# A change to a kernel

A Trainium2 kernel in Tile. Each change is traced through the code before it is run; then its result is given, and at the end why.

## The inputs

From the reference program:

~~~python
D_MODEL = 1024
BATCH = 1
SEQ = 1024
DEPTH = 2
CHUNK = 64
SB_HEADS = 8
SB_HEAD_DIM = D_MODEL // 16
SB_WIDTH = SB_HEADS * SB_HEAD_DIM
SB_BLOCK = 128
HG_HEAD_DIM = D_MODEL // 8
HG_HEADS = 4
HG_WIDTH = HG_HEADS * HG_HEAD_DIM
HG_CHUNK = CHUNK // 4
MIX_WIDTH = SB_WIDTH + HG_WIDTH
IN_WIDTH = 3 * SB_WIDTH + 4 * HG_WIDTH
SPLIT_POINTS = (SB_WIDTH, 2 * SB_WIDTH, 3 * SB_WIDTH,
                3 * SB_WIDTH + HG_WIDTH, 3 * SB_WIDTH + 2 * HG_WIDTH,
                3 * SB_WIDTH + 3 * HG_WIDTH)
CONV_WIDTH = 31
D_FF = 4 * D_MODEL
N_AB = (DEPTH + 1) // 2
N_CONV = DEPTH // 2
RMS_EPS = 1e-6
LN_EPS = 1e-5
kernel_name = "hybrid_stickbreak_hgrn2_conformer_trunk"
_first_inputs = setup_inputs
_narrow_inputs = setup_inputs
~~~

The reference program's inputs, by name, type and shape:

~~~text
x: float32 [1, 1024, 1024]
norm_mix_g: float32 [2, 1024]
norm_ffn_g: float32 [2, 1024]
w_in_ab: float32 [1, 1024, 3584]
w_out_ab: float32 [1, 1024, 1024]
hg_lb_logits: float32 [3, 512]
hg_norm_g: float32 [1, 4, 128]
conv_w_glu: float32 [1, 1024, 2048]
conv_b_glu: float32 [1, 2048]
conv_w_dw: float32 [1, 31, 1024]
conv_b_dw: float32 [1, 1024]
conv_ln_g: float32 [1, 1024]
conv_ln_b: float32 [1, 1024]
conv_w_pw: float32 [1, 1024, 1024]
conv_b_pw: float32 [1, 1024]
w_ff1: float32 [2, 1024, 4096]
w_ff2: float32 [2, 4096, 1024]
final_norm_g: float32 [1024]
~~~

## The kernel

This version passes the check below.

~~~python
from contextlib import ExitStack
import concourse.bass as bass
import concourse.tile as tile
from concourse import mybir
from concourse.masks import make_identity
from concourse._compat import with_exitstack
F32 = mybir.dt.float32
F32R = mybir.dt.float32r
BF16 = mybir.dt.bfloat16
AF = mybir.ActivationFunctionType
ALU = mybir.AluOpType
PSUM = bass.MemoryType.PSUM
P = 128
D = 1024
T = 1024
H = 512
KT = D // P
FT = 32
NTAP = 31
HALO = NTAP - 1
STOP = False
PANELS = (
    "v0a qk0a v0b qk0b qk1a qk1b f0a q0a i0a f0b q0b i0b g0a g0b "
    "qk2a qk2b v1a v1b qk3a qk3b f1a f1b q1a q1b i1a i1b g1a g1b "
    "qk4a qk4b v2a v2b qk5a qk5b f2a f2b q2a q2b i2a i2b g2a g2b "
    "qk6a qk6b v3a v3b qk7a qk7b f3a f3b q3a q3b i3a i3b g3a g3b")
A_SPANS = [(4, 5.5, 8), (8, 9.5, 13), (17.5, 19, 22), (22, 23.5, 27), (31.5, 33, 36), (36, 37.5, 41), (46, 47, 51), (51, 53, 53)]
G_SPANS = [(9, 14), (12, 18), (25, 30), (28, 33), (39, 44), (42, 47), (53, 58)]
G31_SPAN = (0, 1)
GF = 8
PRIO = 400
V_MIX, V_FFN, V_LB, V_HGN = 0, 16, 32, 44
V_BGLU, V_DW, V_BDW, V_LNG, V_LNB, V_BPW, V_FIN = 48, 64, 312, 320, 328, 336, 344
NV = 352
@with_exitstack
def kernel_body(
    ctx: ExitStack,
    tc: tile.TileContext,
    xT: bass.AP,
    vecs: bass.AP,
    w_in: bass.AP,
    w_out: bass.AP,
    w_glu: bass.AP,
    w_pw: bass.AP,
    w_ff1: bass.AP,
    w_ff2: bass.AP,
    out: bass.AP,
):
    nc = tc.nc
    PE, ACT, DVE, POOL = nc.tensor, nc.scalar, nc.vector, nc.gpsimd
    const = ctx.enter_context(tc.tile_pool(name="const", bufs=1))
    wp = ctx.enter_context(tc.tile_pool(name="wp", bufs=3))
    up = ctx.enter_context(tc.tile_pool(name="up", bufs=16))
    hx = ctx.enter_context(tc.tile_pool(name="hx", bufs=2 * KT))
    tp = ctx.enter_context(tc.tile_pool(name="tp", bufs=2))
    pm = ctx.enter_context(tc.tile_pool(name="pm", bufs=2, space=PSUM))
    vec = const.tile([P, NV], F32, name="vec")
    nc.scalar.dma_start(vec, vecs)
    ident = const.tile([P, P], F32, name="ident")
    make_identity(nc, ident)
    ones = const.tile([P, P], F32, name="ones")
    DVE.memset(ones, 1.0)
    nhalf = const.tile([P, 4], F32, name="nhalf")
    POOL.memset(nhalf, -0.5)
    o_dram = [tc.dram_tile([P, T], F32, name=f"o_dram{i}") for i in range(KT)]
    def panel(src, n):
        raw = wp.tile([P, KT * P], F32, tag="wraw", name="wraw", bufs=2)
        nc.sync.dma_start(raw[:, :n], src)
        hl = wp.tile([P, 2, KT * P], F32R, tag="whl", name="whl")
        with tc.high_priority(offset=PRIO):
            ACT.activation(hl[:, 0, :n], raw[:, :n], AF.Copy)
            DVE.tensor_tensor(hl[:, 1, :n], raw[:, :n], hl[:, 0, :n].bitcast(F32), ALU.subtract)
        return hl
    def gemm(ps, hl, mov, koff=0, start=True, stop=True):
        n = len(mov)
        for k in range(n):
            c = slice((k + koff) * P, (k + koff + 1) * P)
            hi, lo = mov[k]
            PE.matmul(ps, hl[:, 0, c], hi, start=start and k == 0, stop=False)
            PE.matmul(ps, hl[:, 0, c], lo, start=False, stop=False)
            PE.matmul(ps, hl[:, 1, c], hi, start=False, stop=stop and k == n - 1)
    def stats(pool, tag, src, count, eps, dst):
        ps = pool.tile([P, H], F32, tag=tag, name="st")
        for c in range(4):
            PE.matmul(ps[:, 2 * c:2 * c + 2], src[:, c * P:(c + 1) * P], ones[:, 0:2],
                      start=True, stop=True, skip_group_check=True)
        m = tp.tile([P, 4], F32, tag="st_m", name="st_m")
        DVE.tensor_scalar(m, ps[:, 0:8:2], 1.0 / count, eps, ALU.mult, ALU.add)
        r = tp.tile([P, 4], F32, tag="st_r", name="st_r")
        POOL.tensor_tensor(r, m, nhalf, ALU.pow)
        t = tp.tile([P, 4], F32, tag="st_t", name="st_t")
        DVE.tensor_tensor(t, r, r, ALU.mult)
        DVE.tensor_tensor(t, t, m, ALU.mult)
        DVE.tensor_scalar(t, t, -0.5, 1.5, ALU.mult, ALU.add)
        DVE.tensor_tensor(r, r, t, ALU.mult)
        pb = pool.tile([P, H], F32, tag=tag, name="stb")
        for c in range(4):
            dg = tp.tile([P, P], F32, tag="st_dg", name="st_dg")
            DVE.tensor_scalar(dg, ident, r[:, c:c + 1], None, ALU.mult)
            PE.matmul(pb[:, c * P:(c + 1) * P], ones, dg, start=True, stop=True, skip_group_check=True)
        ACT.activation(dst, pb, AF.Copy)
    def colsum_sq(src, each=None):
        acc = tp.tile([P, H], F32, tag="acc", name="acc", bufs=1)
        for k in range(KT):
            x = src(k)
            if each is not None:
                each(k, x)
            if k == 0:
                ACT.activation(acc, x, AF.Square)
            else:
                sq = tp.tile([P, H], F32, tag="sq", name="sq")
                ACT.activation(sq, x, AF.Square)
                DVE.tensor_tensor(acc, acc, sq, ALU.add)
        return acc
    def split(t, x):
        ACT.activation(t[:, 0], x, AF.Copy)
        DVE.tensor_tensor(t[:, 1], x, t[:, 0].bitcast(F32), ALU.subtract)
    def utile(name):
        return up.tile([P, 2, H], F32R, tag="u", name=name)
    def parts(ts):
        return [(t[:, 0], t[:, 1]) for t in ts]
    def htile(name):
        return hx.tile([P, H], F32, tag="hx", name=name)
    def scaled(src, gcol, r):
        us = []
        for k in range(KT):
            t = tp.tile([P, H], F32, tag="sq", name="un")
            DVE.scalar_tensor_tensor(t, src(k), vec[:, gcol + k:gcol + k + 1], r, ALU.mult, ALU.mult)
            us.append(utile("u"))
            split(us[k], t)
        return parts(us)
    s1 = ctx.enter_context(ExitStack())
    wk = s1.enter_context(tc.tile_pool(name="wk", bufs=1))
    pz = s1.enter_context(tc.tile_pool(name="pz", bufs=2, space=PSUM))
    xs = [[htile("xk") for _ in range(KT)] for _ in range(2)]
    for hf in range(2):
        for k in range(KT):
            nc.sync.dma_start(xs[hf][k], xT[:, k, hf * H:(hf + 1) * H])
    us = []
    for k in range(KT):
        us.append(utile("u"))
        g = vec[:, V_MIX + k:V_MIX + k + 1]
        with tc.high_priority(offset=PRIO):
            ACT.activation(us[k][:, 0], xs[0][k], AF.Copy, scale=g)
            DVE.scalar_tensor_tensor(us[k][:, 1], xs[0][k], g, us[k][:, 0].bitcast(F32), ALU.mult, ALU.subtract)
    u0 = [parts(us), None]
    rm0 = wk.tile([P, H], F32, name="rm0")
    stats(pz, "tr", colsum_sq(lambda k: xs[0][k]), D, 1e-6, rm0)
    rm1 = wk.tile([P, H], F32, tag="ot", name="rm1", bufs=2)
    stats(pz, "tr", colsum_sq(lambda k: xs[1][k]), D, 1e-6, rm1)
    u0[1] = scaled(lambda k: xs[1][k], V_MIX, rm1)
    lg = vec[:, V_LB:V_LB + 12].rearrange("p (r h) -> p r h", r=3)
    lb = const.tile([P, 4], F32, name="lb")
    lbc = const.tile([P, 4], F32, name="lbc")
    mx = wk.tile([P, 4], F32, name="lbmx")
    ex = wk.tile([P, 3, 4], F32, name="lbex")
    DVE.tensor_tensor(mx, lg[:, 0], lg[:, 1], ALU.max)
    DVE.tensor_tensor(mx, mx, lg[:, 2], ALU.max)
    for r in range(3):
        DVE.tensor_tensor(ex[:, r], lg[:, r], mx, ALU.subtract)
    ACT.activation(ex, ex, AF.Exp)
    DVE.tensor_tensor(mx, ex[:, 0], ex[:, 1], ALU.add)
    DVE.tensor_tensor(mx, mx, ex[:, 2], ALU.add)
    DVE.reciprocal(mx, mx)
    DVE.tensor_tensor(lb, ex[:, 0], mx, ALU.mult)
    DVE.tensor_scalar(lbc, lb, -1.0, 1.0, ALU.mult, ALU.add)
    identb = wk.tile([P, P], BF16, name="identb")
    DVE.tensor_copy(identb, ident)
    negm = wk.tile([P, P], BF16, name="negm")
    POOL.memset(negm, 0.0)
    POOL.affine_select(negm, negm, pattern=[[-1, P]], compare_op=ALU.is_gt, fill=-1e30,
                       base=0, channel_multiplier=1)
    cmask = wk.tile([P, P], F32, name="cmask")
    POOL.memset(cmask, 1.0)
    POOL.affine_select(cmask, cmask, pattern=[[1, P]], compare_op=ALU.is_ge, fill=0.0,
                       base=0, channel_multiplier=-1)
    cm = cmask.rearrange("p (b s) -> p b s", s=32)
    POOL.affine_select(cm, cm, pattern=[[-32, 4], [0, 32]], compare_op=ALU.is_ge,
                       fill=0.0, base=0, channel_multiplier=1)
    N_QK, N_V, N_F, N_Q, N_I, N_G = 0, 8, 12, 16, 20, 24
    wl = {}
    def w_panel(n):
        if n not in wl:
            wl[n] = panel(w_in[n], D)
        return wl[n]
    def proj(n, hf, turn=False):
        ps = pm.tile([P, H], F32, tag="mm", name="mm")
        gemm(ps, w_panel(n), u0[hf])
        if hf and not turn:
            return ps
        raw = wk.tile([P, H], F32, tag="raw", name="raw", bufs=2)
        with tc.high_priority(offset=PRIO):
            if hf:
                ACT.activation(raw, ps, AF.Copy)
            else:
                DVE.tensor_tensor(raw, ps, rm0, ALU.mult)
            if turn:
                for c in range(4):
                    PE.transpose(ps[:, c * P:(c + 1) * P], raw[:, c * P:(c + 1) * P], ident)
                return ps.rearrange("p (c f) -> p c f", c=4)
        return raw
    kl = wk.tile([P, T], F32R, name="kl")
    qs, kd, vn, vh = {}, {}, {}, {}
    def v_proj(pr, hf):
        if hf == 0:
            vn[pr] = wk.tile([P, KT, P], F32, tag="vn", name="vn")
        pt = proj(N_V + pr, hf, turn=True)
        with tc.high_priority(offset=PRIO):
            ACT.activation(vn[pr][:, 4 * hf:4 * hf + 4], pt, AF.Copy)
    def qk_proj(hd, hf):
        if hf == 0:
            kd[hd] = wk.tile([P, T], F32R, tag="kd", name="kd", bufs=2)
        qs[hd, hf] = wk.tile([P, H], F32R, tag="qs", name="qs", bufs=3)
        a, b = (slice(0, 64), slice(64, 128)) if hd % 2 == 0 else (slice(64, 128), slice(0, 64))
        tk = slice(hf * H, (hf + 1) * H)
        ps = proj(N_QK + hd, hf)
        with tc.high_priority(offset=PRIO):
            ACT.activation(kd[hd][b, tk], ps[b], AF.Copy)
            ACT.activation(qs[hd, hf][a], ps[a], AF.Copy)
            DVE.tensor_tensor(kl[a, tk], ps[b], kd[hd][b, tk].bitcast(F32), ALU.subtract)
            DVE.tensor_tensor(qs[hd, hf][b], ps[a], qs[hd, hf][a].bitcast(F32), ALU.subtract)
        nc.gpsimd.dma_start(kd[hd][a, tk], kd[hd][b, tk])
    def v_split(hd, hf):
        h = hd % 2
        t = wk.tile([P, 4, P], F32R, tag=f"vh{hf}", name="vh", bufs=2 - hf)
        hi, lo = t[:, :, 64 * h:64 * h + 64], t[:, :, 64 - 64 * h:128 - 64 * h]
        src = vn[hd // 2][:, 4 * hf:4 * hf + 4, 64 * h:64 * h + 64]
        ACT.activation(hi, src, AF.Copy)
        DVE.tensor_tensor(lo, src, hi.bitcast(F32), ALU.subtract)
        vh[hd, hf] = t
    def attn(hd, hf):
        rows = slice(0, 64) if hd % 2 == 0 else slice(64, 128)
        other = slice(64, 128) if hd % 2 == 0 else slice(0, 64)
        live = {}
        def weights(i):
            nk = (i + 1) * P
            be = wk.tile([P, T], F32, tag="be", name="be", bufs=3)
            ke = wk.tile([P, T], F32, tag="ke", name="ke", bufs=2)
            q = slice((i % 4) * P, (i % 4 + 1) * P)
            for c0 in range(0, nk, H):
                w = min(H, nk - c0)
                z = pz.tile([P, H], F32, tag="z", name="z")
                PE.matmul(z[:, :w], qs[hd, hf][:, q], kd[hd][:, c0:c0 + w], start=True, stop=False)
                if c0 + w == nk:
                    PE.matmul(z[:, w - P:w], identb, negm, start=False, stop=False, skip_group_check=True)
                PE.matmul(z[:, :w], qs[hd, hf][rows, q], kl[rows, c0:c0 + w], start=False, stop=True)
                ACT.activation(ke[:, c0:c0 + w], z[:, :w], AF.Sigmoid, scale=-0.125)
                ACT.activation(be[:, c0:c0 + w], z[:, :w], AF.Sigmoid, scale=0.125)
            kr = ke[:, 0:nk][:, ::-1]
            DVE.tensor_tensor_scan(kr, kr, kr, 1.0, ALU.mult, ALU.min)
            DVE.tensor_tensor(be[:, 0:nk - 1], be[:, 0:nk - 1], ke[:, 1:nk], ALU.mult)
            live[i] = be
        def apply(g, nb, b0):
            qo = g * 256
            i0 = 4 * hf + 2 * g
            pt = pz.tile([P, H], F32, tag="tr", name="wtr")
            pairs = [(0, 0), (0, 1), (1, 0), (1, 1)]
            last = b0 == nb - 2
            if last:
                pairs.remove((1, 0))
            for x, (b, i) in enumerate(pairs):
                PE.transpose(pt[:, x * P:(x + 1) * P],
                             live[i0 + i][:, (b0 + b) * P:(b0 + b + 1) * P], ident)
            n = len(pairs) * P
            wt = wk.tile([P, 2, H], F32R, tag="wt", name="wt", bufs=2)
            ACT.activation(wt[:, 0, :n], pt[:, :n], AF.Copy)
            DVE.tensor_tensor(wt[:, 1, :n], pt[:, :n], wt[:, 0, :n].bitcast(F32), ALU.subtract)
            def mul(b, part, start, stop):
                o = P if last and b == 1 else 0
                PE.matmul(live["av"][:, qo + o:qo + 256], vh[hd, (b0 + b) // 4][:, (b0 + b) % 4, :],
                          wt[:, part, b * 256:b * 256 + 256 - o],
                          start=start, stop=stop, skip_group_check=not (start or stop))
            mul(0, 0, last, False)
            mul(1, 0, False, False)
            mul(1, 1, False, False)
            mul(0, 1, False, b0 == 0)
        def begin():
            if hf == 0:
                v_split(hd, 0)
                v_split(hd, 1)
            live["av"] = pz.tile([P, H], F32, tag="av", name="av")
        def end():
            ot = wk.tile([P, H], F32, tag="ot", name="ot", bufs=2)
            ACT.activation(ot[rows], live["av"][other], AF.Copy)
            DVE.tensor_tensor(ot[rows], live["av"][rows], ot[rows], ALU.add)
            nc.scalar.dma_start(o_dram[hd // 2][rows, hf * H:(hf + 1) * H], ot[rows])
        steps = [begin]
        for g in range(2):
            i0 = 4 * hf + 2 * g
            steps += [lambda i=i0: weights(i), lambda i=i0 + 1: weights(i)]
            steps += [lambda g=g, nb=i0 + 2, b0=b0: apply(g, nb, b0) for b0 in range(i0, -1, -2)]
        return steps + [end]
    two = lambda t: t.rearrange("p (b two) -> p b two", two=2)
    bc = lambda t, n, s: t.unsqueeze(2).broadcast_to([P, n, s])
    hin, carry = {}, {}
    def hg_proj(hd, what, hf):
        n = {"f": N_F, "q": N_Q, "i": N_I, "g": N_G}[what] + hd
        src = proj(n, hf, turn=what == "i")
        t = htile("h" + what)
        with tc.high_priority(offset=PRIO):
            if what == "f":
                ACT.activation(t, src, AF.Sigmoid)
                DVE.tensor_scalar(t, t, lbc[:, hd:hd + 1], lb[:, hd:hd + 1], ALU.mult, ALU.add)
            elif what == "q":
                ACT.activation(t, src, AF.Copy)
            elif what == "i":
                t = t.rearrange("p (c v) -> p c v", c=4)
                ACT.activation(t, src, AF.Copy)
            elif what == "g":
                ACT.activation(t, src, AF.Sigmoid)
                DVE.tensor_tensor(t, t, src, ALU.mult)
        hin[hd, what, hf] = t
    def hg(hd, hf, dst):
        L = {}
        def gates():
            ff, qd = hin[hd, "f", hf], hin[hd, "q", hf]
            pp = htile("hp")
            b16 = lambda t: t.rearrange("p (b s) -> p b s", s=16)
            POOL.memset(pp, 0.0)
            DVE.tensor_copy(b16(pp)[:, :, 0], b16(ff)[:, :, 0])
            DVE.memset(b16(ff)[:, :, 0], 0.0)
            DVE.tensor_tensor_scan(pp, ff, pp, 1.0, ALU.mult, ALU.add)
            tot = wk.tile([P, 32], F32, tag="tot", name="tot")
            DVE.tensor_copy(tot, b16(pp)[:, :, 15])
            DVE.tensor_tensor(qd, qd, pp, ALU.mult)
            DVE.tensor_copy(b16(ff)[:, :, 0], b16(pp)[:, :, 0])
            DVE.tensor_scalar(ff, ff, -1.0, 1.0, ALU.mult, ALU.add)
            DVE.reciprocal(pp, pp)
            L["rtot"] = wk.tile([P, 16], F32, tag="rtot", name="rtot")
            DVE.tensor_copy(L["rtot"], b16(pp)[:, 0::2, 15])
            DVE.tensor_tensor(ff, ff, pp, ALU.mult)
            L["tots"] = [tot]
            for lv in range(3):
                n = 16 >> lv
                x = wk.tile([P, n], F32, tag=f"tot{n}", name="tots")
                DVE.tensor_tensor(x, two(L["tots"][-1])[:, :, 0], two(L["tots"][-1])[:, :, 1], ALU.mult)
                L["tots"].append(x)
        def scores():
            ff, qd = hin[hd, "f", hf], hin[hd, "q", hf]
            z = pz.tile([P, 4, P], F32, tag="z", name="zs")
            for c in range(4):
                cc = slice(c * P, (c + 1) * P)
                PE.matmul(z[:, c], ff[:, cc], qd[:, cc], start=True, stop=True, skip_group_check=True)
            return z
        def level0():
            ff, qd, tot = hin[hd, "f", hf], hin[hd, "q", hf], L["tots"][0]
            b32 = lambda t: t.rearrange("p (b two s) -> p b two s", two=2, s=16)
            DVE.tensor_tensor(b32(qd)[:, :, 0], b32(qd)[:, :, 0], bc(L["rtot"], 16, 16), ALU.mult)
            DVE.tensor_tensor(b32(ff)[:, :, 0], b32(ff)[:, :, 0], bc(two(tot)[:, :, 0], 16, 16), ALU.mult)
            L["sT"] = tp.tile([P, H], F32, tag="acc", name="sT", bufs=1).rearrange("p (c q) -> p c q", c=4)
            z = scores()
            DVE.tensor_tensor(L["sT"], z, cmask.unsqueeze(1).broadcast_to([P, 4, P]), ALU.mult)
            w32 = lambda t: t.rearrange("p (b s) -> p b s", s=32)
            DVE.tensor_tensor(w32(qd), w32(qd), bc(two(tot)[:, :, 0], 16, 32), ALU.mult)
            DVE.tensor_tensor(w32(ff), w32(ff), bc(two(tot)[:, :, 1], 16, 32), ALU.mult)
        def level(lv):
            ff, qd, sT = hin[hd, "f", hf], hin[hd, "q", hf], L["sT"]
            s = 16 << lv
            z = scores()
            for b in range(0, P, 2 * s):
                ACT.activation(sT[b:b + s, :, b + s:b + 2 * s], z[b:b + s, :, b + s:b + 2 * s], AF.Copy)
            nb = H // (2 * s)
            qv = qd.rearrange("p (b two s) -> p b two s", two=2, s=s)
            kv = ff.rearrange("p (b two s) -> p b two s", two=2, s=s)
            tv = two(L["tots"][lv])
            DVE.tensor_tensor(qv[:, :, 1], qv[:, :, 1], bc(tv[:, :, 0], nb, s), ALU.mult)
            DVE.tensor_tensor(kv[:, :, 0], kv[:, :, 0], bc(tv[:, :, 1], nb, s), ALU.mult)
        def state():
            ff, iv = hin[hd, "f", hf], hin[hd, "i", hf]
            pt = pz.tile([P, 4, P], F32, tag="tr", name="ktr")
            for c in range(4):
                PE.transpose(pt[:, c], ff[:, c * P:(c + 1) * P], ident)
            kn = wk.tile([P, H], F32, tag="kn", name="kn").rearrange("p (c d) -> p c d", c=4)
            ACT.activation(kn, pt, AF.Copy)
            n = 4 if hf == 0 else 3
            kv = pz.tile([P, 4, P], F32, tag="tr", name="kv")
            for c in range(n):
                PE.matmul(kv[:, c], kn[:, c], iv[:, c], start=True, stop=True, skip_group_check=True)
            before = [carry.get(hd)]
            st = tp.tile([P, H], F32, tag="sq", name="state").rearrange("p (c v) -> p c v", c=4)
            for c in range(n):
                if c == 3:
                    carry[hd] = new = wk.tile([P, P], F32, tag="carry", name="carry")
                else:
                    new = st[:, c]
                if before[-1] is None:
                    DVE.tensor_copy(new, kv[:, c])
                else:
                    DVE.scalar_tensor_tensor(new, before[-1], L["tots"][3][:, c:c + 1], kv[:, c],
                                             ALU.mult, ALU.add)
                before.append(new)
            L["before"] = before
        def output():
            qd, iv, before = hin[hd, "q", hf], hin[hd, "i", hf], L["before"]
            av = pz.tile([P, 4, P], F32, tag="av", name="ho")
            for c in range(4):
                PE.matmul(av[:, c], iv[:, c], L["sT"][:, c], start=True, stop=before[c] is None)
                if before[c] is not None:
                    PE.matmul(av[:, c], before[c], qd[:, c * P:(c + 1) * P], start=False, stop=True)
            L["av"] = av.rearrange("p c q -> p (c q)")
            sq = tp.tile([P, H], F32, tag="sq", name="hsq")
            ACT.activation(sq, L["av"], AF.Square)
            L["rh"] = wk.tile([P, H], F32, tag="ot", name="hrh", bufs=2)
            stats(pz, "tr", sq, P, 1e-6, L["rh"])
        def finish():
            rh = L["rh"]
            DVE.scalar_tensor_tensor(rh, L["av"], vec[:, V_HGN + hd:V_HGN + hd + 1], rh, ALU.mult, ALU.mult)
            DVE.tensor_tensor(rh, rh, hin[hd, "g", hf], ALU.mult)
            dst(rh)
        return [gates, level0, lambda: level(1), lambda: level(2), state, output, finish]
    def spread(*spans):
        todo = [(a + (b - a) * (i + 0.5) / len(x), j, i) for j, (x, a, b) in enumerate(spans)
                for i in range(len(x))]
        for _, j, i in sorted(todo):
            spans[j][0][i]()
    ht = [[None] * KT, [None] * KT]
    def hs(hf):
        return lambda k: ht[hf][k]
    def o_out(k, hf):
        def put(t):
            nc.scalar.dma_start(o_dram[k][:, hf * H:(hf + 1) * H], t)
        return put
    def load_o(hf, ks):
        us = {}
        for k in ks:
            raw = wp.tile([P, KT * P], F32, tag="wraw", name="oraw", bufs=2)
            nc.scalar.dma_start(raw[:, :H], o_dram[k][:, hf * H:(hf + 1) * H])
            us[k] = utile("ou")
            split(us[k], raw[:, :H])
        return us
    def project(w, u, hf, bias=None):
        for n in range(KT):
            hl = panel(w[n], D)
            ps = pm.tile([P, H], F32, tag="mm", name="mm")
            gemm(ps, hl, u)
            d = hs(hf)(n)
            with tc.high_priority(offset=PRIO):
                if bias is None:
                    DVE.tensor_tensor(d, d, ps, ALU.add)
                else:
                    DVE.scalar_tensor_tensor(d, ps, vec[:, bias + n:bias + n + 1], d, ALU.add, ALU.add)
    def load_x(hf):
        for n in range(KT):
            ht[hf][n] = htile("ht")
            nc.scalar.dma_start(ht[hf][n], xT[:, n, hf * H:(hf + 1) * H])
    panels = []
    for name in PANELS.split():
        f, n, hf = name[:-2], int(name[-2]), "ab".index(name[-1])
        if f == "v":
            panels.append(lambda n=n, hf=hf: v_proj(n, hf))
        elif f == "qk":
            panels.append(lambda n=n, hf=hf: qk_proj(n, hf))
        else:
            panels.append(lambda f=f, n=n, hf=hf: hg_proj(n, f, hf))
    spans = [(panels, 0, len(panels))]
    for hd, (a, b, c) in enumerate(A_SPANS):
        spans += [(attn(hd, 0), a, b)] + ([(attn(hd, 1), b, c)] if hd < 7 else [])
    for n, (a, b) in enumerate(G_SPANS):
        spans.append((hg(n // 2, n % 2, o_out(4 + n // 2, n % 2)), a, b))
    spread(*spans)
    ou = []
    for hf in range(2):
        us = load_o(hf, (4, 5, 6, 0, 1, 2))
        if hf:
            us[7] = utile("ou")
            spread((attn(7, 1), 0, 1), (hg(3, 1, lambda x: split(us[7], x)), *G31_SPAN))
        load_x(hf)
        us.update(load_o(hf, (3,) if hf else (7, 3)))
        ou.append(parts([us[k] for k in range(KT)]))
        if hf == 0:
            project(w_out, ou[0], 0)
    s1.close()
    tq = ctx.enter_context(tc.tile_pool(name="tq", bufs=2))
    hid_p = ctx.enter_context(tc.tile_pool(name="hid", bufs=9))
    cv = ctx.enter_context(tc.tile_pool(name="cv", bufs=1))
    pm2 = ctx.enter_context(tc.tile_pool(name="pm2", bufs=1, space=PSUM))
    def mm():
        return pm2.tile([P, H], F32, tag="mm2", name="mm2", bufs=4)
    def rt():
        return tq.tile([P, H], F32, tag="rbc", name="rbc", bufs=2)
    def norm(hf, gcol):
        r = rt()
        stats(pm2, "st", colsum_sq(hs(hf)), D, 1e-6, r)
        return scaled(hs(hf), gcol, r)
    def mlp_norm(layer, hf):
        return norm(hf, V_FFN + 8 * layer)
    def mlp(layer, hf, u):
        for f0 in range(0, FT, GF):
            hid = []
            for f in range(f0, f0 + GF):
                hl = panel(w_ff1[layer, f], D)
                ps = mm()
                gemm(ps, hl, u)
                with tc.high_priority(offset=PRIO):
                    t = tq.tile([P, H], F32, tag="relu", name="relu")
                    ACT.activation(t, ps, AF.Relu)
                    hh = hid_p.tile([P, 2, H], F32R, tag="hid", name="hid")
                    ACT.activation(hh[:, 0], t, AF.Square)
                    s = tq.tile([P, H], F32, tag="sqr", name="sqr")
                    ACT.activation(s, t, AF.Square)
                    DVE.tensor_tensor(hh[:, 1], s, hh[:, 0].bitcast(F32), ALU.subtract)
                hid.append(hh)
                yield
            for n in range(KT):
                hl = panel(w_ff2[layer, n, :, f0 * P:(f0 + GF) * P], GF * P)
                ps = mm()
                gemm(ps, hl, parts(hid))
                d = hs(hf)(n)
                with tc.high_priority(offset=PRIO):
                    DVE.tensor_tensor(d, d, ps, ALU.add)
                yield
    halo = cv.tile([P, KT, HALO], F32, name="halo")
    def glu(hf, u, c):
        hl = panel(w_glu[KT + c], D)
        pg = pm.tile([P, H], F32, tag="mm", name="pg")
        gemm(pg, hl, u)
        hl = panel(w_glu[c], D)
        pa = pm.tile([P, H], F32, tag="mm", name="pa")
        gemm(pa, hl, u)
        a = cv.tile([P, HALO + H], F32, tag="ay", name="a", bufs=9)
        tg = tq.tile([P, H], F32, tag="tg", name="tg", bufs=1)
        with tc.high_priority(offset=PRIO):
            ACT.activation(tg, pg, AF.Sigmoid, bias=vec[:, V_BGLU + KT + c:V_BGLU + KT + c + 1])
            DVE.scalar_tensor_tensor(a[:, HALO:], pa, vec[:, V_BGLU + c:V_BGLU + c + 1], tg, ALU.add, ALU.mult)
            if hf == 0:
                POOL.memset(a[:, :HALO], 0.0)
                POOL.tensor_copy(halo[:, c], a[:, H:H + HALO])
            else:
                POOL.tensor_copy(a[:, :HALO], halo[:, c])
        return a
    def conv(a, c):
        y = cv.tile([P, HALO + H], F32, tag="ay", name="y", bufs=9)
        y = y[:, :H]
        w = lambda j: vec[:, V_DW + c * NTAP + j:V_DW + c * NTAP + j + 1]
        DVE.tensor_scalar(y, a[:, 0:H], w(0), vec[:, V_BDW + c:V_BDW + c + 1], ALU.mult, ALU.add)
        for j in range(1, NTAP):
            DVE.scalar_tensor_tensor(y, a[:, j:j + H], w(j), y, ALU.mult, ALU.add)
        return y
    def ln_silu(ys):
        acc = tp.tile([P, H], F32, tag="acc", name="lacc", bufs=1)
        DVE.tensor_tensor(acc, ys[0], ys[1], ALU.add)
        for c in range(2, KT):
            DVE.tensor_tensor(acc, acc, ys[c], ALU.add)
        ps = pm2.tile([P, H], F32, tag="st", name="mean")
        PE.matmul(ps, ones, acc, start=True, stop=True)
        mu = tp.tile([P, H], F32, tag="sq", name="mu")
        ACT.activation(mu, ps, AF.Copy, scale=1.0 / D)
        for c in range(KT):
            DVE.tensor_tensor(ys[c], ys[c], mu, ALU.subtract)
        r = rt()
        stats(pm2, "st", colsum_sq(lambda c: ys[c]), D, 1e-5, r)
        res = []
        for c in range(KT):
            DVE.tensor_tensor(ys[c], ys[c], r, ALU.mult)
            DVE.tensor_scalar(ys[c], ys[c], vec[:, V_LNG + c:V_LNG + c + 1],
                              vec[:, V_LNB + c:V_LNB + c + 1], ALU.mult, ALU.add)
            sg = tp.tile([P, H], F32, tag="sq", name="sg")
            ACT.activation(sg, ys[c], AF.Sigmoid)
            DVE.tensor_tensor(sg, ys[c], sg, ALU.mult)
            res.append(utile("cu"))
            split(res[c], sg)
        return parts(res)
    def pw(cu, hf):
        project(w_pw, cu, hf, V_BPW)
    def final(hf):
        r = rt()
        src = hs(hf)
        stats(pm2, "st", colsum_sq(src), D, 1e-6, r)
        for k in range(KT):
            o = tq.tile([P, H], F32, tag="sqr", name="fo")
            DVE.scalar_tensor_tensor(o, src(k), vec[:, V_FIN + k:V_FIN + k + 1], r, ALU.mult, ALU.mult)
            nc.scalar.dma_start(out[:, k, hf * H:(hf + 1) * H], o)
    def steps(gen, n=None):
        for _ in range(n if n is not None else 1000):
            if next(gen, gen) is gen:
                break
    def glu_conv(hf, u, gen, skip):
        ys = []
        for c in range(KT):
            a = glu(hf, u, c)
            ys.append(conv(a, c))
            if c >= skip:
                steps(gen, 4)
        steps(gen, 4 * skip)
        return ys
    ua = mlp_norm(0, 0)
    project(w_out, ou[1], 1)
    if STOP:
        return
    m = mlp(0, 0, ua)
    steps(m, 16)
    ub = mlp_norm(0, 1)
    steps(m)
    ug = norm(0, V_MIX + 8)
    m = mlp(0, 1, ub)
    steps(m, 8)
    ys = glu_conv(0, ug, m, 0)
    cu = ln_silu(ys)
    steps(m)
    ug = norm(1, V_MIX + 8)
    pw(cu, 0)
    ua = mlp_norm(1, 0)
    m = mlp(1, 0, ua)
    ys = glu_conv(1, ug, m, 3)
    cu = ln_silu(ys)
    steps(m, 24)
    pw(cu, 1)
    ub = mlp_norm(1, 1)
    steps(m)
    final(0)
    m = mlp(1, 1, ub)
    steps(m)
    final(1)
def _panels(w):
    import numpy as np
    k, n = w.shape
    return np.ascontiguousarray(w.reshape(k // P, P, n // P, P).transpose(2, 1, 0, 3).reshape(n // P, P, k))
def _cols(v):
    import numpy as np
    return np.ascontiguousarray(v.reshape(-1, P).T)
def layout(inputs):
    import numpy as np
    a = {k: np.asarray(v) for k, v in inputs.items()}
    cols = []
    for hd in range(8):
        qk = [np.arange(64) + 64 * hd, np.arange(64) + 512 + 64 * hd]
        cols += qk if hd % 2 == 0 else qk[::-1]
    cols = np.concatenate(cols + [np.arange(512) + c for c in (1024, 2048, 1536, 2560, 3072)])
    dw = a["conv_w_dw"][0].T.reshape(KT, P, NTAP).transpose(1, 0, 2).reshape(P, KT * NTAP)
    vecs = np.concatenate([
        _cols(a["norm_mix_g"]), _cols(a["norm_ffn_g"]), _cols(a["hg_lb_logits"]), _cols(a["hg_norm_g"]),
        _cols(a["conv_b_glu"]), dw, _cols(a["conv_b_dw"]), _cols(a["conv_ln_g"]), _cols(a["conv_ln_b"]),
        _cols(a["conv_b_pw"]), _cols(a["final_norm_g"])], axis=1)
    return {
        "xT": np.ascontiguousarray(a["x"][0].T.reshape(KT, P, T).transpose(1, 0, 2)),
        "vecs": np.ascontiguousarray(vecs),
        "w_in": _panels(a["w_in_ab"][0][:, cols]),
        "w_out": _panels(a["w_out_ab"][0]),
        "w_glu": _panels(a["conv_w_glu"][0]),
        "w_pw": _panels(a["conv_w_pw"][0]),
        "w_ff1": np.stack([_panels(w) for w in a["w_ff1"]]),
        "w_ff2": np.stack([_panels(w) for w in a["w_ff2"]]),
    }
def kernel(**inputs):
    import numpy as np
    import concourse.bacc as _bacc
    import concourse.tile as _tile
    from concourse import mybir as _mybir
    from concourse.bass_utils import run_bass_kernel_spmd as _run
    nc = _bacc.Bacc("TRN2", target_bir_lowering=False, num_devices=1)
    arrays = layout(inputs)
    args = [nc.dram_tensor(k, v.shape, _mybir.dt.from_np(v.dtype), kind="ExternalInput").ap()
            for k, v in arrays.items()]
    args.append(nc.dram_tensor("outT", (P, KT, T), F32, kind="ExternalOutput").ap())
    with _tile.TileContext(nc) as tc:
        kernel_body(tc, *args)
    r = _run(nc, [arrays], core_ids=[0])
    got = r.results[0]["outT"]
    return np.ascontiguousarray(got.transpose(2, 1, 0).reshape(1, T, D))
~~~

## The check

Each version is built for the chip and then run in the instruction-level simulator with its race detector on. The run must end, and the outputs must be finite and agree with the reference within bounds. A version can fail by a data race, a semaphore race, a deadlock, NaN or inf, wrong values, a read of memory that it has not written, or a refusal by the build. The simulator fills memory that was never written with NaN and refuses most reads of bytes that still belong to an earlier tile. Tile gives a tile its slot at its first write; tiles of one tag take their slots in the order in which the code first writes them, while other ready work may be reordered; a deadlock over slots is found when the kernel is built.

## Change 1, to the kernel above

~~~diff
--- before.py
+++ after.py
@@ -19,14 +19,14 @@
 NTAP = 31
 HALO = NTAP - 1
 STOP = False
-PANELS = (
+TOKENS = (
     "v0a qk0a v0b qk0b qk1a qk1b f0a q0a i0a f0b q0b i0b g0a g0b "
     "qk2a qk2b v1a v1b qk3a qk3b f1a f1b q1a q1b i1a i1b g1a g1b "
     "qk4a qk4b v2a v2b qk5a qk5b f2a f2b q2a q2b i2a i2b g2a g2b "
-    "qk6a qk6b v3a v3b qk7a qk7b f3a f3b q3a q3b i3a i3b g3a g3b")
-A_SPANS = [(4, 5.5, 8), (8, 9.5, 13), (17.5, 19, 22), (22, 23.5, 27), (31.5, 33, 36), (36, 37.5, 41), (46, 47, 51), (51, 53, 53)]
-G_SPANS = [(9, 14), (12, 18), (25, 30), (28, 33), (39, 44), (42, 47), (53, 58)]
-G31_SPAN = (0, 1)
+    "qk6a v3a qk7a f3a q3a i3a g3a qk6b v3b qk7b L "
+    "f3b q3b i3b g3b o0 o1 o2 o3 o4 o5 o6 o7 N " + 16 * "m " )
+A_SPANS = [(4, 5.5, 5.5, 8), (8, 9.5, 9.5, 13), (17.5, 19, 19, 22), (22, 23.5, 23.5, 27), (31.5, 33, 33, 36), (36, 37.5, 37.5, 41), (44, 46, 51, 64), (46, 50, 64, 78)]
+G_SPANS = [(9, 14), (12, 18), (25, 30), (28, 33), (39, 44), (42, 47), (48, 52), (58, 74)]
 GF = 8
 PRIO = 400
 V_MIX, V_FFN, V_LB, V_HGN = 0, 16, 32, 44
@@ -144,7 +144,7 @@
             ACT.activation(us[k][:, 0], xs[0][k], AF.Copy, scale=g)
             DVE.scalar_tensor_tensor(us[k][:, 1], xs[0][k], g, us[k][:, 0].bitcast(F32), ALU.mult, ALU.subtract)
     u0 = [parts(us), None]
-    rm0 = wk.tile([P, H], F32, name="rm0")
+    rm0 = wk.tile([P, H], F32, tag="rm0", name="rm0")
     stats(pz, "tr", colsum_sq(lambda k: xs[0][k]), D, 1e-6, rm0)
     rm1 = wk.tile([P, H], F32, tag="ot", name="rm1", bufs=2)
     stats(pz, "tr", colsum_sq(lambda k: xs[1][k]), D, 1e-6, rm1)
@@ -178,11 +178,17 @@
     POOL.affine_select(cm, cm, pattern=[[-32, 4], [0, 32]], compare_op=ALU.is_ge,
                        fill=0.0, base=0, channel_multiplier=1)
     N_QK, N_V, N_F, N_Q, N_I, N_G = 0, 8, 12, 16, 20, 24
-    wl = {}
+    wl = []
+    done = set()
     def w_panel(n):
-        if n not in wl:
-            wl[n] = panel(w_in[n], D)
-        return wl[n]
+        for m, hl in wl:
+            if m == n:
+                return hl
+        hl = panel(w_in[n], D)
+        wl.append((n, hl))
+        if len(wl) > 2:
+            wl.pop(0)
+        return hl
     def proj(n, hf, turn=False):
         ps = pm.tile([P, H], F32, tag="mm", name="mm")
         gemm(ps, w_panel(n), u0[hf])
@@ -275,14 +281,13 @@
             mul(1, 1, False, False)
             mul(0, 1, False, b0 == 0)
         def begin():
-            if hf == 0:
-                v_split(hd, 0)
-                v_split(hd, 1)
+            v_split(hd, hf)
             live["av"] = pz.tile([P, H], F32, tag="av", name="av")
         def end():
             ot = wk.tile([P, H], F32, tag="ot", name="ot", bufs=2)
             ACT.activation(ot[rows], live["av"][other], AF.Copy)
             DVE.tensor_tensor(ot[rows], live["av"][rows], ot[rows], ALU.add)
+            done.add((hd // 2, hf, hd % 2))
             nc.scalar.dma_start(o_dram[hd // 2][rows, hf * H:(hf + 1) * H], ot[rows])
         steps = [begin]
         for g in range(2):
@@ -418,18 +423,20 @@
         return lambda k: ht[hf][k]
     def o_out(k, hf):
         def put(t):
+            done.add((k, hf))
             nc.scalar.dma_start(o_dram[k][:, hf * H:(hf + 1) * H], t)
         return put
     def load_o(hf, ks):
         us = {}
+        assert len([d for d in done if d[1] == hf]) == 12, (hf, done)
         for k in ks:
             raw = wp.tile([P, KT * P], F32, tag="wraw", name="oraw", bufs=2)
             nc.scalar.dma_start(raw[:, :H], o_dram[k][:, hf * H:(hf + 1) * H])
             us[k] = utile("ou")
             split(us[k], raw[:, :H])
         return us
-    def project(w, u, hf, bias=None):
-        for n in range(KT):
+    def project(w, u, hf, bias=None, ns=range(KT)):
+        for n in ns:
             hl = panel(w[n], D)
             ps = pm.tile([P, H], F32, tag="mm", name="mm")
             gemm(ps, hl, u)
@@ -443,45 +450,21 @@
         for n in range(KT):
             ht[hf][n] = htile("ht")
             nc.scalar.dma_start(ht[hf][n], xT[:, n, hf * H:(hf + 1) * H])
-    panels = []
-    for name in PANELS.split():
-        f, n, hf = name[:-2], int(name[-2]), "ab".index(name[-1])
-        if f == "v":
-            panels.append(lambda n=n, hf=hf: v_proj(n, hf))
-        elif f == "qk":
-            panels.append(lambda n=n, hf=hf: qk_proj(n, hf))
+    late = []
+    def mm():
+        return late[3].tile([P, H], F32, tag="mm2", name="mm2", bufs=4) if late else \
+            pm.tile([P, H], F32, tag="mm", name="mm")
+    def norm(hf, gcol):
+        acc = colsum_sq(hs(hf))
+        if late:
+            r = rt()
+            stats(late[3], "st", acc, D, 1e-6, r)
         else:
-            panels.append(lambda f=f, n=n, hf=hf: hg_proj(n, f, hf))
-    spans = [(panels, 0, len(panels))]
-    for hd, (a, b, c) in enumerate(A_SPANS):
-        spans += [(attn(hd, 0), a, b)] + ([(attn(hd, 1), b, c)] if hd < 7 else [])
-    for n, (a, b) in enumerate(G_SPANS):
-        spans.append((hg(n // 2, n % 2, o_out(4 + n // 2, n % 2)), a, b))
-    spread(*spans)
-    ou = []
-    for hf in range(2):
-        us = load_o(hf, (4, 5, 6, 0, 1, 2))
-        if hf:
-            us[7] = utile("ou")
-            spread((attn(7, 1), 0, 1), (hg(3, 1, lambda x: split(us[7], x)), *G31_SPAN))
-        load_x(hf)
-        us.update(load_o(hf, (3,) if hf else (7, 3)))
-        ou.append(parts([us[k] for k in range(KT)]))
-        if hf == 0:
-            project(w_out, ou[0], 0)
-    s1.close()
-    tq = ctx.enter_context(tc.tile_pool(name="tq", bufs=2))
-    hid_p = ctx.enter_context(tc.tile_pool(name="hid", bufs=9))
-    cv = ctx.enter_context(tc.tile_pool(name="cv", bufs=1))
-    pm2 = ctx.enter_context(tc.tile_pool(name="pm2", bufs=1, space=PSUM))
-    def mm():
-        return pm2.tile([P, H], F32, tag="mm2", name="mm2", bufs=4)
+            r = wk.tile([P, H], F32, tag="rm0", name="rbc0")
+            stats(pz, "tr", acc, D, 1e-6, r)
+        return scaled(hs(hf), gcol, r)
     def rt():
-        return tq.tile([P, H], F32, tag="rbc", name="rbc", bufs=2)
-    def norm(hf, gcol):
-        r = rt()
-        stats(pm2, "st", colsum_sq(hs(hf)), D, 1e-6, r)
-        return scaled(hs(hf), gcol, r)
+        return late[0].tile([P, H], F32, tag="rbc", name="rbc", bufs=2)
     def mlp_norm(layer, hf):
         return norm(hf, V_FFN + 8 * layer)
     def mlp(layer, hf, u):
@@ -492,11 +475,16 @@
                 ps = mm()
                 gemm(ps, hl, u)
                 with tc.high_priority(offset=PRIO):
-                    t = tq.tile([P, H], F32, tag="relu", name="relu")
+                    if late:
+                        t = late[0].tile([P, H], F32, tag="relu", name="relu")
+                        hh = late[1].tile([P, 2, H], F32R, tag="hid", name="hid")
+                        s = late[0].tile([P, H], F32, tag="sqr", name="sqr")
+                    else:
+                        t = wk.tile([P, H], F32, tag="raw", name="relu", bufs=2)
+                        hh = utile("hid")
+                        s = wk.tile([P, H], F32, tag="raw", name="sqr", bufs=2)
                     ACT.activation(t, ps, AF.Relu)
-                    hh = hid_p.tile([P, 2, H], F32R, tag="hid", name="hid")
                     ACT.activation(hh[:, 0], t, AF.Square)
-                    s = tq.tile([P, H], F32, tag="sqr", name="sqr")
                     ACT.activation(s, t, AF.Square)
                     DVE.tensor_tensor(hh[:, 1], s, hh[:, 0].bitcast(F32), ALU.subtract)
                 hid.append(hh)
@@ -509,6 +497,43 @@
                 with tc.high_priority(offset=PRIO):
                     DVE.tensor_tensor(d, d, ps, ALU.add)
                 yield
+    ou = {}
+    ms = []
+    def load_ou(hf):
+        ou[hf] = load_o(hf, (4, 5, 6, 0, 1, 2, 7, 3))
+        ou[hf] = parts([ou[hf][k] for k in range(KT)])
+    def first_norm():
+        ms.append(mlp(0, 0, mlp_norm(0, 0)))
+    gemms = []
+    for name in TOKENS.split():
+        if name == "L":
+            gemms.append(lambda: (load_x(0), load_ou(0)))
+        elif name == "N":
+            gemms.append(first_norm)
+        elif name == "m":
+            gemms.append(lambda: next(ms[0]))
+        elif name[0] == "o":
+            gemms.append(lambda n=int(name[1]): project(w_out, ou[0], 0, ns=[n]))
+        else:
+            f, n, hf = name[:-2], int(name[-2]), "ab".index(name[-1])
+            if f == "v":
+                gemms.append(lambda n=n, hf=hf: v_proj(n, hf))
+            elif f == "qk":
+                gemms.append(lambda n=n, hf=hf: qk_proj(n, hf))
+            else:
+                gemms.append(lambda f=f, n=n, hf=hf: hg_proj(n, f, hf))
+    spans = [(gemms, 0, len(gemms))]
+    for hd, (a, b, c, d) in enumerate(A_SPANS):
+        spans += [(attn(hd, 0), a, b), (attn(hd, 1), c, d)]
+    for n, (a, b) in enumerate(G_SPANS):
+        spans.append((hg(n // 2, n % 2, o_out(4 + n // 2, n % 2)), a, b))
+    spread(*spans)
+    s1.close()
+    tq = ctx.enter_context(tc.tile_pool(name="tq", bufs=2))
+    hid_p = ctx.enter_context(tc.tile_pool(name="hid", bufs=9))
+    cv = ctx.enter_context(tc.tile_pool(name="cv", bufs=1))
+    pm2 = ctx.enter_context(tc.tile_pool(name="pm2", bufs=1, space=PSUM))
+    late += [tq, hid_p, cv, pm2]
     halo = cv.tile([P, KT, HALO], F32, name="halo")
     def glu(hf, u, c):
         hl = panel(w_glu[KT + c], D)
@@ -583,11 +608,13 @@
                 steps(gen, 4)
         steps(gen, 4 * skip)
         return ys
-    ua = mlp_norm(0, 0)
+    m = ms[0]
+    load_x(1)
+    load_ou(1)
+    steps(m, 16)
     project(w_out, ou[1], 1)
     if STOP:
         return
-    m = mlp(0, 0, ua)
     steps(m, 16)
     ub = mlp_norm(0, 1)
     steps(m)
~~~

### Trace

1. Hunks in order.
 - `PANELS` becomes `TOKENS`, with late b-half projections, `L`, `o0..o7`, `N` and 16 `m`. `A_SPANS` gets four numbers per head, `G_SPANS` eight entries.
 - `rm0` gets a tag in `wk`.
 - `wl` becomes a two-entry list (tag `whl`, 3 slots).
 - `begin` runs `v_split(hd, hf)` for its own half only (tags `vh0`, `vh1`, `vn`).
 - `done` and an assert are added, and `project` takes `ns`.
 - `mm`, `norm`, `mlp` are moved up with pre-`late` variants on `pm`, `pz` "tr", `wk` "raw"/"rm0" and `up`.
 - The spread now holds layer-0 half-0 out-projection, norm and 16 MLP steps. The tail runs `load_x(1)`, `load_ou(1)`, `steps(m, 16)`.

2. Token times. Lines 1 to 3 hold 14 tokens each, 0 to 41. Then qk6a 42, v3a 43, qk7a 44, f3a..g3a 45..48, qk6b 49, v3b 50, qk7b 51, `L` 52, f3b..g3b 53..56, o0..o7 57..64, `N` 65, m 66..81. There are 82 items, and item i runs at i + 0.5.

3. Does `w_panel` return the right panel? f0a, q0a, i0a leave [q0, i0], so f0b misses, reloads `w_in[n]` and leaves [i0, f0]; q0b and i0b also reload. Matches are by `m == n`, so only cost changes. At most two cached tiles plus one new one are live, within 3 slots. Closed.

4. Assert in `load_o`. For hf 0, attn(6,0) ends before 46, attn(7,0) before 50, and hg(3,0) finishes at 48 + 4*6.5/7 = 51.71, before `L` at 52.5. Eight triples plus four pairs is 12. For hf 1 everything ends by 78. It holds.

5. Attention operands. `kd` has 2 slots: kd[6] at 42.5 and kd[7] at 44.5, with head 5's last use before 41. attn(6,0) reads columns below 512 only, which qk6a wrote. attn(6,1) begins at 51.5, after qk6b (49.5) and v3b (50.5). `vh0` holds heads 6 and 7 in its two slots; `vh1` of head 6 is done before 64 and head 7's starts at 64.5. vn[2] is last read at about 37.6, before v3a at 43.5. `kl` rows differ by head parity. Closed.

6. `up`, 16 slots. `L` takes u0[0]'s eight (last reader g3a; later projections read u0[1]). `N` takes u0[1]'s eight after g3b. `hid` takes ou[0]'s eight after o7. The 16 `m` finish eight ff1 and eight ff2 steps, so `load_ou(1)` can take the hid slots. `hx` at `L`: 8 `ht`, then f, q, i, g and `hp`, 13 of 16. Closed.

7. `tp` tags used by `N`. `norm` calls `colsum_sq`, which writes `acc = tp.tile([P, H], F32, tag="acc", name="acc", bufs=1)`. The same single slot is used by `L["sT"] = tp.tile([P, H], F32, tag="acc", name="sT", bufs=1)` in `level0`. Can `N` fall within an `sT` lifetime?
 hg(3,1) has span (58, 74) and seven steps: gates 59.14, level0 61.43, level(1) 63.71, level(2) 66.0, state 68.29, output 70.57, finish 72.86. `N` is at 65.5. So `sT` is written at 61.43 and last read in `output` at 70.57, `PE.matmul(av[:, c], iv[:, c], L["sT"][:, c], ...)`. The norm's `acc` is first written in between.

8. Does that only delay the norm, since other ready work may move ahead? `acc` must wait until the output matmuls have read `sT`. The question is whether those matmuls can run without anything behind `acc`.
 - `output` writes `ho`, tag "av" of `pz`. The earlier first write on that tag is attn(7,1)'s `live["av"]`, made by its first `apply`. That attention has 13 steps over 64..78; `apply` is step 3, at 64 + 14*3.5/13 = 67.77, before 70.57. By tag order `ho` is written after it.
 - That `apply` needs `wt`, copied from `pt`, a tile of tag "tr" (67.77). The norm's `stats(pz, "tr", acc, ...)` made its `st` and `stb` tiles on "tr" at 65.5, so their first writes come before that `pt`.
 - The first write of `st` is a matmul whose stationary operand is `src`, which is `acc`.
 The chain closes: `acc` waits for `sT`'s release, that for `output`, that for attn(7,1)'s `av`, that for `pt`, that for `st`, that for `acc`.

9. A second arm, independent of "av". `state` takes `ktr` and `kv` on "tr" (68.29), also after the norm's `st`. Its `st` tile uses tag "sq" with two slots, behind seven `sq` tiles of `colsum_sq`; the third of these needs the first released by `DVE.tensor_tensor(acc, acc, sq, ALU.add)`, which needs `acc`. `before[1]` comes from `state`, and `output` multiplies with it. So `output` is blocked this way too.

10. Did the earlier version meet this? There hg(3,1) ran in its own spread with attn(7,1), and `mlp_norm(0, 0)` came after `s1.close()`. No `colsum_sq` fell between a `level0` and its `output`; the initial ones precede all hg steps. The overlap is new.

11. Remaining places. `raw` serves `relu` then `sqr`, 2 slots, each read within one step. `rm0` as `rbc0`: the old tile's last reader is g3a, so the slot is free. PSUM stays at 2 banks in `pm` plus three tags of two in `pz`, eight in all; `pm2` opens after `s1.close()`. hg(3,1)'s `ho` and attn(7,1)'s `av` fit two slots. The new operations keep the engines they had, and no GpSimd operand lies in PSUM.

12. Weighing. The one fault found is the circular slot wait on tag "acc": the norm at 65.5 lies between `level0` at 61.43 and `output` at 70.57. It rests on the code order of first writes on "acc", "av", "tr" and "sq", so no reordering of other work frees it. The forecast is a deadlock over slots, found while the kernel is built, before any values exist.

Verdict before the run: it deadlocks (chance of passing: 4 in 100).

### Result

The version deadlocked.

~~~text
DeadlockException: Deadlock detected!
Tile ht_5924 (needed by I-5925, InstDMACopy from kernel.py::452) is waiting for a slot of tag 'hx' of pool 'hx' (bufs=16); all of that tag's slots are held by hf_4524, hg_4665, hi_4621, hq_4572, ht_4423, ht_4425, ht_4427, ht_4429, ht_4431, ht_4433, ht_4435, ht_4437, ht_5916, ht_5918, ht_5920, ht_5922.
Tile sq_5061 (needed by I-5062, InstActivation from kernel.py::112) is waiting for a slot of tag 'sq' (without tag= or offset=, a tile's tag is its name) of pool 'tp' (bufs=2); all of that tag's slots are held by sq_5055, sq_5058.
Tile acc_5053 (needed by I-5054, InstActivation from kernel.py::109) is waiting for a slot of tag 'acc' (without tag= or offset=, a tile's tag is its name) of pool 'tp' (bufs=1); all of that tag's slots are held by sT_4879.
Tile whl_5334 (needed by I-5335, InstActivation from kernel.py::71) is waiting for a slot of tag 'whl' (without tag= or offset=, a tile's tag is its name) of pool 'wp' (bufs=3); all of that tag's slots are held by whl_5170, whl_5222, whl_5285.
Tile wraw_5473 (needed by I-5474, InstDMACopy from kernel.py::68) is waiting for a slot of tag 'wraw' (without tag= or offset=, a tile's tag is its name) of pool 'wp' (bufs=2); all of that tag's slots are held by wraw_5332, wraw_5381.
Tile be_5510 (needed by I-5516, InstActivation from kernel.py::254) is waiting for a slot of tag 'be' (without tag= or offset=, a tile's tag is its name) of pool 'wk' (bufs=3); all of that tag's slots are held by be_5145, be_5205, be_5458.
If the tiles on a line above must be live at the same time, raise bufs= for their tag or give some of them another tag.
  line 682, in kernel: with _tile.TileContext(nc) as tc:
~~~

## Trying a fix

Steps 7 to 9 found it: acc_5053 is the norm's tile, sT_4879 holds the one "acc" slot, and sq_5061 waits behind sq_5055 and sq_5058. A repair must keep `N` outside `level0` to `output`; moving hg(3,1) later keeps its overlap with the MLP.

~~~diff
--- before.py
+++ after.py
@@ -27,5 +27,5 @@
     "f3b q3b i3b g3b o0 o1 o2 o3 o4 o5 o6 o7 N " + 16 * "m " )
 A_SPANS = [(4, 5.5, 5.5, 8), (8, 9.5, 9.5, 13), (17.5, 19, 19, 22), (22, 23.5, 23.5, 27), (31.5, 33, 33, 36), (36, 37.5, 37.5, 41), (44, 46, 51, 64), (46, 50, 64, 78)]
-G_SPANS = [(9, 14), (12, 18), (25, 30), (28, 33), (39, 44), (42, 47), (48, 52), (58, 74)]
+G_SPANS = [(9, 14), (12, 18), (25, 30), (28, 33), (39, 44), (42, 47), (48, 52), (65, 78)]
 GF = 8
 PRIO = 400
~~~

Span (65, 78) puts `gates` at 65.93, `level0` at 67.79, `output` at 75.21 and `finish` at 77.07, all after `N` at 65.5, so "acc" and "sq" are free for the norm. The four inputs keep their `hx` slots longer, yet 13 of 16 suffice until `load_x(1)`. "av" and "ot" hold two live tiles at most. The remaining risk is a second fault in the moved MLP or the tail that the deadlock hid. Chance of passing: 86 in 100.

The patched version passed the check.

The pass confirms that moving `hg(3,1)` behind the norm removes the cycle, and the check finds no second fault behind it; the patched version was not run on a chip. It cures the fault. "A repair must keep `N` outside" is too strong for the cycle itself: a slot of its own for `sT` would break it too. Under a new tag such a slot takes 2 KiB more per partition, though, and by a count of the printed tiles less than that is left of the roughly 208 KiB that the Trainium skill's SBUF page gives as usable, so that form of the repair may be refused for lack of room. Given up is the overlap of `gates`, `level0` and `level(1)` with the half-0 out-projection.

## Why change 1 failed

A tile keeps its slot until its last reader has run. With `bufs=1`, nothing on which that reader depends may wait for the next tile of the tag. The rule comes from slots being given at first write, in code order within a tag. Before the change no `colsum_sq` fell between a `level0` and its `output`: `hg(3,1)` finished in its own spread, and the layer-0 norm came after `s1.close()`.

On a chip. The build stops while the instructions are being ordered, so no program exists and nothing reaches a chip.

The trace in hindsight. Steps 7 to 9 decided it, and they hold: the message shows both the `acc` pair and the `sq` wait. It does not name the `av` chain of step 8, so that arm is likely only, and the pass does not test it alone. The `ht` wait, at the fifth tile of `load_x(1)`, is likely a consequence: the eight `ht` tiles of half 0 and f, q, i, g of the stalled `hg(3,1)` hold the other twelve `hx` slots. The patched version leaves every tag as it was and passes, so the order of the steps was enough to close the fault.

To carry over. When a block is interleaved into a schedule with work that shares a `bufs=1` tag, place both on one time line and check whether a first write on that tag falls between the other tile's first write and its last read. If one does, check whether that last read depends on the moved block, by its data or by slots of other tags queued behind it. If it depends on that first write, or on work that waits behind it, it is a deadlock; otherwise, in a kernel like this one with no manual order, barrier or control flow, the new tile merely waits.
